# A change to a kernel

A Trainium2 kernel in raw Bass. Each change is traced through the code before it is run; then its result is given, and at the end why.

## The inputs

From the reference program:

~~~python
D_MODEL = 1024
BATCH = 1
SEQ = 2048
DEPTH = 1
DEC_BATCH = 8
DEC_SEQ = 8
PAST_LEN = 16384
PAGE_SIZE = 128
PLE_DIM = 256
MIX_WIDTH = D_MODEL
POOL_WIDTH = MIX_WIDTH // 2
POOL_WINDOWS = (2, 4, 8, 16)
POOL_GROUPS = len(POOL_WINDOWS)
POOL_GROUP_DIM = POOL_WIDTH // POOL_GROUPS
POOL_BUF = max(POOL_WINDOWS) - 1
GLA_VDIM = MIX_WIDTH - POOL_WIDTH
GLA_HEADS = 4
GLA_HEAD_V = GLA_VDIM // GLA_HEADS
GLA_KDIM = GLA_VDIM // 2
GLA_HEAD_K = GLA_KDIM // GLA_HEADS
GLA_GATE_RANK = 16
GLA_GATE_NORMALIZER = 16.0
GLA_CHUNK = 64
D_FF = 2816
CONV_W = 3
CONV_BUF = CONV_W - 1
EPS = 1e-6
SPLIT_IDX = (
    POOL_WIDTH,
    POOL_WIDTH + GLA_KDIM,
    POOL_WIDTH + 2 * GLA_KDIM,
    POOL_WIDTH + 2 * GLA_KDIM + GLA_VDIM,
    POOL_WIDTH + 2 * GLA_KDIM + GLA_VDIM + GLA_GATE_RANK,
)
IN_PROJ_DIM = SPLIT_IDX[-1] + GLA_VDIM
kernel_name = "pool_gla_hybrid_decode_step"
_drawn_inputs = setup_inputs
def setup_inputs(seed: int = 0) -> dict:
    key = jax.random.key(seed)
    ks = list(jax.random.split(key, 32))
    ctr = [0]
    def nrm(shape, scale):
        kk = ks[ctr[0]]
        ctr[0] += 1
        return jax.random.normal(kk, shape, jnp.float32) * scale
    def gain(shape):
        return 1.0 + nrm(shape, 0.02)
    Ld = (DEPTH,)
    return {
        "x_prompt": nrm((BATCH, SEQ, D_MODEL), 1.0),
        "x_sample": nrm((DEC_BATCH, DEC_SEQ, D_MODEL), 1.0),
        "state_pool": nrm(Ld + (DEC_BATCH, POOL_BUF, POOL_WIDTH), 1.0),
        "state_gla": nrm(Ld + (DEC_BATCH, GLA_HEADS, GLA_HEAD_K, GLA_HEAD_V), 1.0),
        "state_conv": nrm(Ld + (DEC_BATCH, CONV_BUF, D_FF), 1.0),
        "p_prompt": nrm(Ld + (BATCH, SEQ, PLE_DIM), 1.0),
        "p_sample": nrm(Ld + (DEC_BATCH, DEC_SEQ, PLE_DIM), 1.0),
        "g_pre_mix": gain(Ld + (D_MODEL,)),
        "w_in": nrm(Ld + (D_MODEL, IN_PROJ_DIM), D_MODEL ** -0.5),
        "w_gk2": nrm(Ld + (GLA_GATE_RANK, GLA_KDIM), GLA_GATE_RANK ** -0.5),
        "b_gk2": nrm(Ld + (GLA_KDIM,), 0.02),
        "w_pool": nrm(Ld + (POOL_GROUPS, POOL_GROUP_DIM, POOL_GROUP_DIM), POOL_GROUP_DIM ** -0.5),
        "pool_scale": gain(Ld + (POOL_WIDTH,)),
        "gla_norm": gain(Ld + (GLA_HEAD_V,)),
        "w_o": nrm(Ld + (MIX_WIDTH, D_MODEL), MIX_WIDTH ** -0.5),
        "g_post_mix": gain(Ld + (D_MODEL,)),
        "g_pre_ffn": gain(Ld + (D_MODEL,)),
        "w_up": nrm(Ld + (D_MODEL, 2 * D_FF), D_MODEL ** -0.5),
        "w_conv": nrm(Ld + (CONV_W, D_FF), CONV_W ** -0.5),
        "b_conv": nrm(Ld + (D_FF,), 0.02),
        "w_down": nrm(Ld + (D_FF, D_MODEL), D_FF ** -0.5),
        "g_post_ffn": gain(Ld + (D_MODEL,)),
        "w_ple": nrm(Ld + (PLE_DIM, D_MODEL), PLE_DIM ** -0.5),
        "w_ple_gate": nrm(Ld + (D_MODEL, D_MODEL), D_MODEL ** -0.5),
    }
def setup_inputs(seed=0):
    import zlib
    import numpy as np
    out = dict(_drawn_inputs(seed))
    spreads = {}
    factors = {'b_gk2': 6.265,
     'pool_scale': 4.401,
     'gla_norm': 6.177,
     'g_post_mix': 3.602,
     'g_pre_ffn': 2.809,
     'b_conv': 5.246,
     'g_post_ffn': 4.94}
    for name, (base, spread) in spreads.items():
        noise = np.random.default_rng([zlib.crc32(name.encode()), seed]).standard_normal(out[name].shape)
        drawn = base * np.exp(spread * noise) if base else spread * noise
        out[name] = __import__('jax').numpy.asarray(drawn.astype(out[name].dtype))
    for name, factor in factors.items():
        out[name] = (out[name] * factor).astype(out[name].dtype)
    return out
~~~

## The kernel

This version passes the check below. Parts that the changes do not touch are left out, as marked.

~~~python
from contextlib import ExitStack
import concourse.bass as bass
from concourse import mybir
F32 = mybir.dt.float32
F32R = mybir.dt.float32r
U8 = mybir.dt.uint8
ALU = mybir.AluOpType
ACT = mybir.ActivationFunctionType
P = 128
D = 1024
KD = D // P
SEQ, NSEQ, SLEN = 2048, 8, 8
# ... lines 13 to 15 left out
HALF = HP + SLEN
T = 2 * HALF
NG = 4
POOLW, POOLG, HIST = 512, 4, 15
WINDOWS = (2, 4, 8, 16)
HEADS, KDIM, VDIM = 4, 64, 128
RANK = 16
FF = 2816
NF = FF // P
PLE = 256
EPS = 1e-6
LN_EXP = "natural_log_exp_and_others"
GATE_NORM = 16.0
ZS = 16 + TOK
ZW = ZS + 2 * 24
LEVELS = (64, 32, 16, 8, 4, 2, 1)
W_IN_COLS = ([768, 896] + [512, 640] + [1024 + P * j for j in range(4)] + [P * j for j in range(4)]
             + [1552 + P * j for j in range(4)])
GLOW_COL = 1536
U_IN, U_O, U_UP, U_DOWN, U_PLE, U_GATE, UNITS = 0, 16, 24, 68, 92, 94, 102
DOWN_PARTS = ((0, 8), (8, 7), (15, 7))
TICKS = 108
OUTS = 92
O_IN, O_O, O_UP, O_DOWN, O_PLE, O_GATE = 0, 16, 24, 68, 76, 84
def tick_of(unit):
    if unit < U_PLE:
        return unit
    if unit < U_GATE:
        return U_PLE + 4 * (unit - U_PLE) + 3
    return unit + 6
class Steps:
    def __init__(self, sem, names):
        self.sem, self.names, self.next = sem, list(names), 0
        assert len(set(self.names)) == len(self.names)
    def did(self, instruction, name):
        assert self.names[self.next] == name, (self.names[self.next], name)
        self.next += 1
        instruction.then_inc(self.sem, 1)
    def at(self, i, name):
        return (i + 1) * len(self.names) + self.names.index(name) + 1
    def before(self, i, name):
        return i * len(self.names) + self.names.index(name) + 1
def staggered(*kinds, n=KD):
    return [f"{kind}{s - d}" for s in range(n + len(kinds) - 1) for d, kind in enumerate(kinds)
            if 0 <= s - d < n]
POOL_ADDS = (1, 3, 4, 6)
POOL_RESTS = (1, 3, 5)
PE_STEPS = (
    ["states_turned", "glow", "gk0", "gk1", "diag", "scores64", "scores32", "scores16", "scores8",
     "scores4", "small4", "v_turned0", "scores2", "small2", "v_turned1", "scores1", "small1",
     "v_small_turned", "kd_turned", "kd_small_turned", "out0", "out1", "out2", "out3", "pool0",
     "out_small", "pool1", "state_small", "pool2", "head0", "pool3", "head1", "head2", "head3",
     "pool_state_turned", "o_half", "p_turned01", "p_turned23",
     "sum_post_ffn"]
)
ACT_STEPS = (
    [f"h_hi{m}" for m in range(KD)]
    + ["pool_history", "conv_state", "glow", "gk_abs", "gk_exp", "gk_log", "decay64", "decay32",
       "decay16", "decay8", "decay4", "v_copied0", "decay2", "v_copied1", "decay1", "v_small",
       "kd_decay", "cum_decay", "kd_copied", "kd_small", "out0", "out1", "u_hi0", "u_hi1", "out2", "silu",
       "out3", "mix_hi0", "u_hi2", "out_small", "mix_hi1", "u_hi3", "out_squares", "mix_hi2",
       "rms_head0", "mix_hi3", "rms_head1", "mix_hi4", "rms_head2", "mix_hi5", "rms_head3", "mix_hi6",
       "mix_hi7", "pool_state", "rms_post_mix0", "rms_post_mix1", "rms_pre_ffn0", "f_hi_h0_0",
       "f_hi_h0_1", "rms_pre_ffn1"]
    + [f"f_hi_h0_{m}" for m in range(2, KD)] + [f"f_hi_h1_{m}" for m in range(KD)]
    + ["p_hi01", "p_hi_small", "p_hi23", "conv_out", "rms_post_ffn"] + [f"x_hi{m}" for m in range(KD)]
)
VEC_STEPS = (
    staggered("h", "h_lo")
    + ["gk_min", "gk", "cumsum0", "cumsum1", "states", "qk", "gap64", "operand64",
       "gap32", "scores_diag", "scores_small_diag", "scores64", "operand32",
       "gap16", "scores32", "operand16", "gap8", "scores16", "operand8", "gap4", "scores8", "operand4",
       "gap2", "scores4", "small4", "operand2", "gap1", "scores2", "small2", "operand1",
       "kd_gap", "scores1", "small1", "kd", "qb", "state0", "edges_scaled", "u_early",
       "u0", "u1", "u2", "u3", "state1", "u_lo0", "u_lo1", "state2", "state3", "mix_lo0", "u_lo2",
       "mix_lo1", "u_lo3", "state_small", "mix_lo2", "out_scaled0", "out_gated0", "mix_lo3",
       "out_scaled1", "out_gated1", "mix_lo4", "out_scaled2", "out_gated2", "mix_lo5",
       "out_scaled3", "out_gated3", "mix_lo6", "mix_lo7", "zeros_mix"]
    + [f"mixed_h{a}_{m}" for a in range(2) for m in range(KD)]
    + [name for a in range(2) for name in staggered(f"f_h{a}_", f"f_lo_h{a}_")
       if name not in [f"f_lo_h{a}_{m}" for m in POOL_RESTS]]
    + ["p_lo01", "p_lo23", "p_lo_small", "zeros_ffn"]
    + [name for name in staggered("ffn", "x_ffn", "x_lo") if name not in [f"x_ffn{m}" for m in POOL_ADDS]]
)
# ... lines 100 to 114 stand in the diff
    with ctx:
        base = [nc.sbuf_base + 31 & ~31]
        top = nc.sbuf_usable_end
        def at(name, shape, dtype, offset):
            return nc.alloc_sbuf_tensor_at(name, shape, dtype, offset=offset)
        def own(name, shape, dtype=F32):
            n = mybir.dt.size(dtype)
            for s in shape[1:]:
                n *= s
            o = base[0]
            base[0] = (o + n + 31) // 32 * 32
            assert base[0] <= top, (name, base[0], top)
            return at(name, shape, dtype, o)
        def region(words):
            o = base[0]
            base[0] += 4 * words
            assert base[0] <= top, (base[0], top)
            return o
        def placed(start, name, shape, dtype, cursor):
            n = 1
            for s in shape[1:]:
                n *= s
            t = at(name, shape, dtype, start + 4 * cursor[0])
            cursor[0] += (n + 7) // 8 * 8
            return t
        ident = own("ident", [P, P])
# ... lines 141 to 152 stand in the diff
        w_glow_hi = own("w_glow_hi", [P, KD * RANK + P], F32R)
        w_glow_lo = own("w_glow_lo", [P, KD * RANK + P], F32R)
        w_pool_hi = own("w_pool_hi", [P, POOLG, P], F32R)
        w_pool_lo = own("w_pool_lo", [P, POOLG, P], F32R)
        z_past = own("z_past", [P, POOLG, 16])
        g_past = own("g_past", [P, 2, NF])
        g_state = own("g_state", [P, 2, 2, NF])
        g_tail = own("g_tail", [P, 2, 2, NF])
        S = own("S", [P, 2, P])
        S_s = own("S_s", [P, 2, 2, P])
        z_in = own("z_in", [P, 2 * HIST * POOLG])
        z_state = own("z_state", [P, 2 * HIST * POOLG])
        started = own("started", [1, 32])
        turned = own("turned", [P, 2, P])
        norm_at = region(2 * T + T)
        squares = at("squares", [P, 2, T], F32, norm_at)
        rms = at("rms", [P, T], F32, norm_at + 4 * 2 * T)
        p_tok = at("p_tok", [P, NG, PLE], F32, norm_at)
        p_small = at("p_small", [16, PLE], F32, norm_at + 4 * 2 * T)
        total = own("total", [P, T])
        xT = own("xT", [P, KD, T])
        stage = [own(f"stage{s}", [P, KD, P]) for s in range(2)]
        w_hi = [own(f"w_hi{s}", [P, KD, P], F32R) for s in range(2)]
        w_lo = [own(f"w_lo{s}", [P, KD, P], F32R) for s in range(2)]
        h_at = region(2 * KD * T)
        h_hi = at("h_hi", [P, KD, T], F32R, h_at)
        h_lo = at("h_lo", [P, KD, T], F32R, h_at + 4 * KD * T)
        ffn_out = at("ffn_out", [P, KD, T], F32, h_at)
        scratch = region(3648)
        c = [0]
        A = placed(scratch, "A", [P, 16, P], F32, c)
        A_s = placed(scratch, "A_s", [SLEN, 8, SLEN], F32, c)
        kd_tok = placed(scratch, "kd_tok", [P, NG, 2, P], F32, c)
        kd_small = placed(scratch, "kd_small", [SLEN, 2, 2 * P], F32, c)
        assert c[0] <= 3648, c
        c = [0]
        gx = placed(scratch, "gx", [P, 2, 268], F32, c)
        cg = placed(scratch, "cg", [P, 2, 266], F32, c)
        yf = placed(scratch, "yf", [P, T], F32, c)
        assert c[0] <= 1600
        normed = placed(scratch, "normed", [P, 2, T], F32, [1600])
        c = [0]
        p_lo = placed(scratch, "p_lo", [P, 2, T], F32R, c)
        p_hi = at("p_hi", [P, 2, T], F32R, scratch + 4 * 1600)
        big = region(2 * NF * T)
        y_hi = at("y_hi", [P, NF, T], F32R, big)
        y_lo = at("y_lo", [P, NF, T], F32R, big + 4 * NF * T)
        c = [0]
        kT = placed(big, "kT", [P, 2, T], F32, c)
        qT = placed(big, "qT", [P, 2, T], F32, c)
        vT = placed(big, "vT", [P, HEADS, T], F32, c)
        ogT = placed(big, "ogT", [P, HEADS, T], F32, c)
        Z = placed(big, "Z", [P, POOLG, ZW], F32, c)
        win_a = placed(big, "win_a", [P, POOLG, ZW], F32, c)
        win_b = placed(big, "win_b", [P, POOLG, ZW], F32, c)
        u_hi = placed(big, "u_hi", [P, 2, T], F32R, c)
        u_lo = placed(big, "u_lo", [P, 2, T], F32R, c)
        cum = placed(big, "cum", [P, 2, T], F32, c)
        gap = placed(big, "gap", [P, 2, T], F32, c)
        opnd = [placed(big, f"opnd{n}", [P, 2, T], F32, c) for n in range(2)]
        v_tok = placed(big, "v_tok", [P, NG, HEADS * P], F32, c)
        v_small = placed(big, "v_small", [SLEN, 2, HEADS * P], F32, c)
        assert c[0] <= 2 * NF * T, c
        queries = [at(f"queries{n}", [P, 2, 2, 2, P], F32, big + 4 * (6 * 2 * T + 3 * POOLG * ZW + n * 2 * T))
                   for n in range(2)]
        outT = at("outT", [P, HEADS, T], F32, big + 4 * 2 * (2 * T))
        out_sq = at("out_sq", [P, HEADS, T], F32, big + 4 * (6 * 2 * T + 2 * POOLG * ZW // 2))
        mixed = at("mixed", [P, KD, T], F32, big)
        c = [0]
        x_tok = placed(big, "x_tok", [P, NG, D], F32, c)
        x_small = placed(big, "x_small", [SLEN, 2, D], F32, c)
        y_tok = placed(big, "y_tok", [P, NG, D], F32, c)
        y_small = placed(big, "y_small", [SLEN, 2, D], F32, c)
        ple = placed(big, "ple", [P, KD, T], F32, c)
        sig = placed(big, "sig", [P, 2, T], F32, c)
        z_state_tok = placed(big, "z_state_tok", [2 * HIST * POOLG, P], F32, c)
        g_state_tok = placed(big, "g_state_tok", [4 * NF, P], F32, c)
        assert c[0] <= 2 * NF * T, c
        x_next = at("x_next", [P, KD, T], F32, big + 4 * (2 * NF * T - KD * T))
        assert c[0] <= 2 * NF * T - KD * T
        raw_at = big + 4 * (NG * D + 2 * D)
        raw_pool = at("raw_pool", [P, POOLG, P], F32, raw_at)
        raw_glow = at("raw_glow", [P, KD, RANK], F32, raw_at + 4 * 512)
        G = [ctx.enter_context(nc.psum_tensor(f"G{n}", [P, 2, 512], F32)) for n in range(2)]
        X = [ctx.enter_context(nc.psum_tensor(f"X{n}", [P, 2, 512], F32)) for n in range(2)]
        def halves(ps):
            return ps[:, :, 0:HALF]
        def split2(ap):
            return ap.rearrange("p (a c) -> p a c", a=2)
        def half(a):
            return slice(HALF * a, HALF * a + HALF)
        def normed_half(m):
            return normed[:, m % 2, half(m // 2 % 2)]
        def group_cols(c):
            return HALF * (c // 2) + P * (c % 2)
        def sem(name):
            return ctx.enter_context(nc.semaphore(name))
        constants_loaded = sem("constants_loaded")
        built = sem("built")
        split_once = sem("split_once")
        staged = [sem(f"staged{s}") for s in range(2)]
        hi_made = sem("hi_made")
        lo_made = sem("lo_made")
        ticks = sem("ticks")
        evacuated = [sem(f"evacuated{n}") for n in range(2)]
        squared = sem("squared")
        summed = sem("summed")
        x_loaded, states_loaded, s_loaded, p_loaded = sem("x_loaded"), sem("states_loaded"), sem("s_loaded"), sem("p_loaded")
        stored_y, stored_pool, stored_gla, stored_conv = sem("stored_y"), sem("stored_pool"), sem("stored_gla"), sem("stored_conv")
        gate_copied, past_in, past_mid = sem("gate_copied"), sem("past_in"), sem("past_mid")
        tap_now, tapped = sem("tap_now"), sem("tapped")
        gelu_made, hidden_hi, hidden_lo = sem("gelu_made"), sem("hidden_hi"), sem("hidden_lo")
        gated, added, y_turned, y_copied = sem("gated"), sem("added"), sem("y_turned"), sem("y_copied")
        last_turned, last_copied, last_packed = sem("last_turned"), sem("last_copied"), sem("last_packed")
        pe_s, act_s, vec_s, pool_s = sem("pe_steps"), sem("act_steps"), sem("vec_steps"), sem("pool_steps")
        pe_, act_, vec_, pool_ = (Steps(pe_s, PE_STEPS), Steps(act_s, ACT_STEPS),
                                  Steps(vec_s, VEC_STEPS), Steps(pool_s, POOL_STEPS))
        x_turned, x_moved = sem("x_turned"), sem("x_moved")
        x_summed, x_rms = sem("x_summed"), sem("x_rms")
        logs = sem("logs")
        passed = sem("passed")
        credited = sem("credited")
        def tick(i, n):
            return i * TICKS + (n + 3)
        def evac(i, o):
            return evacuated[o % 2], i * (OUTS // 2) + (o // 2 + 2)
        def f_lo_done(i, a, m):
            name = f"f_lo_h{a}_{m}"
            return (pool_s, pool_.at(i, name)) if m in POOL_RESTS else (vec_s, vec_.at(i, name))
        def level_view(t, h, side=None):
            w = HALF if h <= 4 else HP
            v = t[:, :, :].rearrange("p d (a c) -> p (d a) c", a=2)[:, :, 0:w]
            v = v.rearrange("p s (n w) -> p s n w", w=2 * h)
            return v if side is None else v[:, :, :, h * side:h * side + h]
        block = ctx.enter_context(nc.Block())
        @block.sync
        def _(sp):
            def one(units, n):
                return units[bass.ds(n, 1), :, :, :].rearrange("o p k c -> (o p) k c")
            def load_unit(i, n, src, parts=KD):
                sp.wait_ge(lo_made, i * UNITS + (n + 1))
                sp.sem_inc(passed, 1)
                sp.dma_start(stage[n_mod(n)][:, 0:parts, :], src).then_inc(staged[n_mod(n)], 16)
            def n_mod(n):
                return n % 2 if isinstance(n, int) else n_parity[0]
            n_parity = [0]
            def load_x(tile, groups, small):
                for g in groups:
                    xp = x_prompt[0, bass.ds(tile * TOK + g * P, P), :]
                    sp.dma_start(x_tok[:, g, :], xp).then_inc(x_loaded, 16)
                if small:
                    xs = x_sample.rearrange("b s d -> s b d")[:, bass.ds(tile * 2, 2), :]
                    sp.dma_start(x_small[:, :, :], xs).then_inc(x_loaded, 16)
                    zs = state_pool[0].rearrange("b t (g c) -> (b t g) c", g=POOLG)
                    sp.dma_start(z_state_tok[:, :], zs[bass.ds(tile * 120, 120), :]).then_inc(states_loaded, 16)
                    gs = state_conv[0].rearrange("b t (f c) -> (b t f) c", f=NF)
                    sp.dma_start(g_state_tok[:, :], gs[bass.ds(tile * 88, 88), :]).then_inc(states_loaded, 16)
            load_x(0, range(NG), True)
            n = [0]
            def constant(dst, src):
                sp.dma_start(dst, src).then_inc(constants_loaded, 16)
                n[0] += 16
            with nc.allow_non_contiguous_dma(reason="small vectors, once"):
# ... lines 316 to 329 stand in the diff
                sp.wait_ge(stored_gla, i * 16 + 16)
                sg = state_gla[0].rearrange("b (d h) k v -> (h k) b d v", h=2)
                sp.dma_start(S_s[:, :, :, :], sg[:, bass.ds(i * 2, 2), :, :]).then_inc(s_loaded, 16)
                for m in range(1, 16):
                    load_unit(i, m, w_in_units[m])
                with sp.Fori(0, KD // 2) as j:
                    for r in range(2):
                        n_parity[0] = r
                        load_unit(i, j * 2 + (U_O + r), one(w_o_units, j * 2 + r))
                sp.wait_ge(act_s, act_.at(i, "pool_state"))
                sp.dma_start(pool_sample[0].rearrange("b t (g c) -> (b t g) c", g=POOLG)
                             [bass.ds(i * 120, 120), :], turned[0:120, 0, :]).then_inc(stored_pool, 16)
                sp.wait_ge(vec_s, vec_.at(i, "state_small"))
                so = gla_sample[0].rearrange("b (d h) k v -> (h k) b d v", h=2)
                sp.dma_start(so[:, bass.ds(i * 2, 2), :, :], S_s[:, :, :, :]).then_inc(stored_gla, 16)
                for r in range(2):
                    load_unit(i, U_UP + r, w_up_units[r])
                for r in range(2):
                    load_unit(i, U_UP + 2 + r, w_up_units[2 + r])
                sp.wait_ge(vec_s, vec_.at(i, f"f_h1_{KD - 1}"))
                pp = p_prompt[0, 0, bass.ds(i * TOK, TOK), :].rearrange("(g p) d -> p g d", p=P)
                sp.dma_start(p_tok[:, :, :], pp).then_inc(p_loaded, 16)
                ps = p_sample[0].rearrange("b s d -> (b s) d")[bass.ds(i * 16, 16), :]
                sp.dma_start(p_small[:, :], ps).then_inc(p_loaded, 16)
                with sp.Fori(2, NF) as f:
                    for r in range(2):
                        n_parity[0] = r
                        load_unit(i, f * 2 + (U_UP + r), one(w_up_units, f * 2 + r))
                with sp.Fori(0, KD // 2) as j:
                    for r in range(6):
                        n_parity[0] = r % 2
                        first, parts = DOWN_PARTS[r % 3]
                        load_unit(i, j * 6 + (U_DOWN + r),
                                  one(w_down_units, j * 2 + r // 3)[:, first:first + parts, :], parts)
                sp.wait_ge(act_s, act_.at(i, "conv_out"))
                sp.dma_start(conv_sample[0].rearrange("b t (f c) -> (b t f) c", f=NF)
                             [bass.ds(i * 88, 88), :], turned[0:88, 1, :]).then_inc(stored_conv, 16)
                for m in range(2):
                    sp.wait_ge(lo_made, i * UNITS + (U_PLE + m + 1))
                    dst = stage[m][:, :, :].rearrange("p (k c) d -> p k (c d)", k=2)
                    sp.dma_start(dst, w_ple_units[m])\
                      .then_inc(staged[m], 16)
                sp.wait_ge(ticks, tick(i, U_PLE - 1))
                sp.sem_inc(passed, 1)
                after = (i + 1) % TILES
                load_x(after, (0, 1), False)
                load_unit(i, U_GATE, w_gate_units[0])
                load_x(after, (2, 3), True)
                with sp.Fori(0, KD // 2 - 1) as j:
                    for r in (1, 2):
                        n_parity[0] = r % 2
                        load_unit(i, j * 2 + (U_GATE + r), one(w_gate_units, j * 2 + r))
                load_unit(i, U_GATE + KD - 1, w_gate_units[KD - 1])
                load_unit(i, UNITS, w_in_units[0])
                sp.wait_ge(y_copied, i * 8 + 16)
                yp = y_prompt[0, bass.ds(i * TOK, TOK), :].rearrange("(g p) d -> p g d", p=P)
                sp.dma_start(yp, y_tok[:, :, :]).then_inc(stored_y, 16)
                ys = y_sample.rearrange("b s d -> s b d")[:, bass.ds(i * 2, 2), :]
                sp.dma_start(ys, y_small[:, :, :]).then_inc(stored_y, 16)
            sp.wait_ge(vec_s, vec_.at(TILES - 1, "state3"))
            sp.dma_start(gla_prompt[0, 0].rearrange("(d h) k v -> (h k) d v", h=2), S[:, :, :]).then_inc(stored_gla, 16)
            sp.wait_ge(last_copied, 1)
            sp.dma_start(pool_prompt[0, 0].rearrange("t (g c) -> (t g) c", g=POOLG),
                         turned[0:60, 0, :]).then_inc(stored_pool, 16)
            sp.wait_ge(last_copied, 2)
            sp.dma_start(conv_prompt[0, 0].rearrange("t (f c) -> (t f) c", f=NF),
                         turned[0:44, 1, :]).then_inc(stored_conv, 16)
            sp.wait_ge(states_loaded, TILES * 32 + 32)
            sp.wait_ge(stored_y, TILES * 32 + 32)
            sp.wait_ge(stored_pool, TILES * 16 + 32)
            sp.wait_ge(stored_gla, TILES * 16 + 32)
            sp.wait_ge(stored_conv, TILES * 16 + 32)
        @block.gpsimd
        def _(pool):
            n = [0]
            def build(instruction):
                n[0] += 1
                instruction.then_inc(built, 1)
                pool.wait_ge(built, n[0])
            build(pool.memset(ones[:, :], 1.0))
            build(pool.memset(ident[:, :], 0.0))
            build(pool.affine_select(out=ident[:, :], in_=ident[:, :], compare_op=ALU.not_equal, fill=1.0,
                                     base=0, pattern=[[-1, P]], channel_multiplier=1))
            sel = rms
            for n_level, h in enumerate(LEVELS):
                m = sel[:, 0:64].rearrange("p (n h) -> p n h", h=h)
                build(pool.memset(sel[:, 0:64], 1.0))
                build(pool.affine_select(out=m, in_=m, compare_op=ALU.is_ge, fill=0.0, base=0,
                                         pattern=[[-2 * h, 64 // h], [0, h]], channel_multiplier=1))
                build(pool.affine_select(out=m, in_=m, compare_op=ALU.is_ge, fill=0.0, base=h - 1,
# ... lines 420 to 422 left out
            for a in range(2):
                for first in (0, P, HP):
                    build(pool.memset(keep[:, a * HALF + first:a * HALF + first + 1], 0.0))
            build(pool.memset(eps[:, :], EPS))
            for g, w in enumerate(WINDOWS):
# ... lines 428 to 436 left out
            with pool.Fori(0, TILES) as i:
# ... lines 438 to 449 left out
                for k, w in enumerate(WINDOWS):
# ... lines 451 to 456 left out
                pool_.did(pool.tensor_copy(z_state[:, :].rearrange("p (s t g) -> p s t g", s=2, g=POOLG), tail),
# ... lines 458 to 461 left out
                for g, w in enumerate(WINDOWS):
# ... lines 463 to 495 left out
            pool.tensor_copy(z_state[:, 0:60].rearrange("p (t g) -> p t g", g=POOLG),
                             z_past[:, :, 1:16].rearrange("p g t -> p t g")).then_inc(last_packed, 1)
        @block.scalar
        def _(act):
# ... lines 500 to 523 left out
            def square(src, i, n):
                act.wait_ge(summed, i * SQUARES + (n + 1))
                dst = squares[:, n % 2 if isinstance(n, int) else parity[0], :]
                act.activation(dst if len(src.shape) == 2 else split2(dst), src, ACT.Square).then_inc(squared, 1)
# ... lines 528 to 540 left out
            act.wait_ge(constants_loaded, 16 * CONSTANTS)
# ... lines 542 to 549 left out
            with act.Fori(0, TILES) as i:
# ... lines 551 to 555 left out
                act_.did(act.activation(z_in[:, :], X[0][:, 0, 0:2 * HIST * POOLG], ACT.Copy), "pool_history")
# ... lines 557 to 561 left out
                def extras(s):
                    if s == 1:
                        for d in range(2):
                            act.wait_ge(pe_s, pe_.at(i, f"gk{d}"))
                            last = act.activation(split2(opnd[0][:, d, :]), halves(X[d]), ACT.Abs,
                                                  bias=bias_gk[:, d:d + 1])
# ... lines 568 to 626 left out
                def pool_split(g):
                    act.wait_ge(pe_s, pe_.at(i, f"pool{g}"))
                    act_.did(act.activation(split2(h_hi[:, g, :]), halves(X[1]), ACT.Copy,
                                            scale=scale_pool[:, g:g + 1]), f"mix_hi{g}")
# ... lines 631 to 726 left out
                def ffn_block(f, last=False):
# ... lines 728 to 735 left out
                    act.activation(cg[:, :, :], gx[:, :, 2:268], ACT.Identity,
                                   scale=taps[:, 2, bass.ds(f, 1)], bias=bias_conv[:, bass.ds(f, 1)])\
# ... lines 738 to 846 left out
        def _(dve):
# ... lines 848 to 859 left out
            def own(i, name):
                dve.wait_ge(vec_s, vec_.at(i, name))
# ... lines 862 to 875 left out
            for n, (s_, value) in enumerate(starts):
# ... lines 877 to 881 left out
            dve.wait_ge(constants_loaded, 16 * CONSTANTS)
# ... lines 883 to 888 left out
            with dve.Fori(0, TILES) as i:
                def scaled(m, x, gain, name, before, ready=None):
# ... lines 891 to 895 left out
                    step(dve.scalar_tensor_tensor(normed[:, m % 2, :], x[:, m, :], gains[:, gain, m:m + 1],
# ... lines 897 to 909 left out
                def gap_step(h):
                    v = level_view(cum, h)
                    mid = v[:, :, :, h - 1:h].broadcast_to(list(v.shape))
# ... lines 913 to 965 left out
                def extras(s):
                    if s == 1:
                        dve.wait_ge(act_s, act_.at(i, "gk_abs"))
                        for d in range(2):
                            last = dve.tensor_scalar(split2(gap[:, d, :]), halves(X[d]), bias_gk[:, d:d + 1], 0.0,
# ... lines 971 to 979 left out
                    if s == 2:
# ... lines 981 to 986 left out
                        for q in range(2):
                            last = dve.tensor_copy(Z[:, :, ZS + 24 * q + 1:ZS + 24 * q + 16],
                                                   z_in[:, 60 * q:60 * q + 60].rearrange("p (t g) -> p g t", g=POOLG))
# ... lines 990 to 1046 left out
                def pooled():
                    dve.wait_ge(pool_s, pool_.at(i, "window16"))
                    for w_, first in ((win_a, 0), (win_b, 1)):
                        early = w_[:, first:POOLG:2, 16:32]
                        last = dve.tensor_tensor(early, early, edge[:, first:POOLG:2, :], ALU.mult)
                    step(last, "edges_scaled")
                    own(i, "edges_scaled")
                    for w_, first in ((win_a, 0), (win_b, 1)):
                        early = w_[:, first:POOLG:2, 16:32]
                        last = dve.tensor_tensor(early, early, Z[:, first:POOLG:2, 16:32], ALU.subtract)
                    step(last, "u_early")
                    for g, w in enumerate(WINDOWS):
# ... lines 1059 to 1069 left out
                def pool_rest(g):
                    dve.wait_ge(act_s, act_.at(i, f"mix_hi{g}"))
                    step(dve.scalar_tensor_tensor(split2(h_lo[:, g, :]), halves(X[1]), scale_pool[:, g:g + 1],
# ... lines 1073 to 1093 left out
                for h in range(HEADS + 1):
                    if h < HEADS:
                        dve.wait_ge(act_s, act_.at(i, f"rms_head{h}"))
                        step(dve.scalar_tensor_tensor(outT[:, h, :], outT[:, h, :], gain_head[:, 0:1],
# ... lines 1098 to 1114 left out
                def norm_mixed(a):
                    dve.wait_ge(act_s, act_.at(i, f"rms_post_mix{a}"))
                    for m in range(KD):
                        step(dve.scalar_tensor_tensor(mixed[:, m, half(a)], mixed[:, m, half(a)],
                                                      gains[:, 1, m:m + 1], rms[:, half(a)],
                                                      ALU.mult, ALU.mult), f"mixed_h{a}_{m}")
                def norm_x(a):
                    for s in range(KD + 1):
                        if s < KD:
# ... lines 1124 to 1131 left out
                            step(dve.scalar_tensor_tensor(normed_half(s), xT[:, s, half(a)],
                                                          gains[:, 2, s:s + 1], rms[:, half(a)],
# ... lines 1134 to 1146 left out
                def ffn_block(f, last=False):
# ... lines 1148 to 1151 left out
                    for t in (1, 0):
                        dve.scalar_tensor_tensor(cg[:, :, :], gx[:, :, t:t + 266], taps[:, t, bass.ds(f, 1)], cg[:, :, :],
# ... lines 1154 to 1198 left out
                for s in range(KD + 2):
# ... lines 1200 to 1203 left out
                    if s < KD:
                        step(dve.scalar_tensor_tensor(ffn_out[:, s, :], ffn_out[:, s, :], gains[:, 3, s:s + 1],
# ... lines 1206 to 1240 left out
        def _(pe):
# ... lines 1242 to 1247 left out
            def product(ps, lhs_hi, lhs_lo, rhs_hi, rhs_lo, start=True, stop=True):
                for n, (l, r) in enumerate(((lhs_hi, rhs_hi), (lhs_lo, rhs_hi), (lhs_hi, rhs_lo))):
# ... lines 1250 to 1253 left out
            def product_half(ps, a, lhs_hi, lhs_lo, rhs_hi, rhs_lo, start, stop):
                for n, (l, r) in enumerate(((lhs_hi, rhs_hi), (lhs_lo, rhs_hi), (lhs_hi, rhs_lo))):
# ... lines 1256 to 1264 left out
            def unit(i, n, s, o, hi, lo, first=0, parts=KD, start=True, stop=True, ready=None):
# ... lines 1266 to 1268 left out
                for k in range(parts):
                    if ready:
                        pe.wait_ge(vec_s, vec_.at(i, ready(k)))
                    last = product(G[o[0]], w_hi[s][:, k, :], w_lo[s][:, k, :], hi[:, first + k, :],
                                   lo[:, first + k, :], start and k == 0, stop and k == parts - 1)
# ... lines 1274 to 1313 left out
            with pe.Fori(0, TILES) as i:
# ... lines 1315 to 1521 left out
                for s in range(2):
                    for k in range(KD):
                        if s == 0:
                            pe.wait_ge(*f_lo_done(i, 1, k))
                        last = half_block(s, k, 1)
                    last.then_inc(ticks, 1)
                with pe.Fori(0, NF - 1) as f:
                    for r in (2, 3):
                        unit(i, f * 2 + (U_UP + r), r % 2, (r % 2, f + ((O_UP + r) // 2 + 1)), h_hi, h_lo)
                pe.wait_ge(p_loaded, i * 32 + 32)
                use(i, 0, vec_, "p_lo_small")
                use(i, 1, act_, "conv_out")
                for n in range(2):
                    for b in range(2):
                        for k in range(2):
                            last = turn(X[n][:, b, P * k:P * k + P], p_tok[:, 2 * n + b, P * k:P * k + P])
                    if n == 0:
                        for k in range(2):
                            last = turn(X[0][:, 0, 256 + 16 * k:272 + 16 * k], p_small[:, P * k:P * k + P], 16)
                    else:
                        pe.wait_ge(past_mid, i * (2 * NF) + (2 * NF + 2))
                        last = turn(X[1][0:88, 0, 256:256 + P], g_tail[:, :, :, :].rearrange("p s t f -> p (s t f)"))
                    pe_.did(last, f"p_turned{'01' if n == 0 else '23'}")
                pe.wait_ge(hidden_lo, i * NF + (NF - 1))
                pe.sem_inc(passed, 1)
                with pe.Fori(0, KD // 2) as j:
                    for r in range(6):
                        first, parts = DOWN_PARTS[r % 3]
                        if r == 2:
                            pe.wait_ge(hidden_lo, i * NF + NF)
                        unit(i, j * 6 + (U_DOWN + r), r % 2, (r // 3, j + (O_DOWN // 2 + 1)), y_hi, y_lo,
                             first, parts, r % 3 == 0, r % 3 == 2)
                use(i, 0, act_, "rms_post_ffn")
                for m in range(KD):
                    s, q = m // 4, m % 4
                    if q == 0:
                        pe.wait_ge(lo_made, i * UNITS + (U_PLE + s + 3))
                    if m == 1:
                        pe.wait_ge(summed, i * SQUARES + (SQUARES + 2))
                        pe_.did(ones_sum(0, total), "sum_post_ffn")
                    pair, free = out_of(O_PLE + m)
                    pe.wait_ge(evacuated[pair], i * (OUTS // 2) + free)
                    for k in range(2):
                        last = product(G[pair], w_hi[s][:, 4 * k + q, :], w_lo[s][:, 4 * k + q, :],
                                       p_hi[:, k, :], p_lo[:, k, :], k == 0, k == 1)
                    last.then_inc(ticks, 1)
                def turn_y(r):
                    pe.wait_ge(added, i * KD + (r + 1))
                    if r < KD - 1:
                        pe.wait_ge(squared, (i + 1) * SQUARES + (r + 2))
                    x = r % 2
                    block_ = sig[:, x, :]
                    for c in range(NG):
                        turn(X[x][:, 0, P * c:P * c + P], block_[:, group_cols(c):group_cols(c) + P])
                    for a in range(2):
                        last = turn(X[x][0:SLEN, 1, P * a:P * a + P], block_[:, HALF * a + HP:HALF * a + HALF])
                    last.then_inc(y_turned, 1)
                unit_pair(i, U_GATE, O_GATE, h_hi, h_lo, lambda k: f"x_lo{k}")
                for x in range(2):
                    steps, n = drained[x]
                    pe.wait_ge(steps.sem, steps.at(i, n))
                pe.sem_inc(passed, 1)
                pe.wait_ge(x_loaded, (i + 2) * (16 * (NG + 1)))
                turn_x(0, 1)
                turn_x(1, 0)
                pe.wait_ge(squared, (i + 1) * SQUARES + 1)
                turn_x(2, 1)
                turn_y(0)
                for m in range(2, KD):
                    unit(i, U_GATE + m, m % 2, out_of(O_GATE + m), h_hi, h_lo)
                    pe.wait_ge(y_copied, i * 8 + (m + 7))
                    if m < KD - 1:
                        turn_x(m + 1, m % 2)
                    else:
                        pe.wait_ge(summed, (i + 1) * SQUARES + (8 + 2))
                        ones_sum(1, total).then_inc(x_summed, 1)
                    turn_y(m - 1)
                pe.wait_ge(x_rms, i + 2)
                turn_y(7)
            pe.wait_ge(y_copied, TILES * 8 + 8)
# ... lines 1602 to 1610 stand in the diff
    import numpy as _np
    import concourse.bacc as _bacc
    from concourse.bass_utils import run_bass_kernel_spmd as _run
    def units(w, cols, width=P):
        w = _np.asarray(w)[0]
        k = w.shape[0] // P
        return _np.stack([w[:, c:c + width].reshape(k, P, width).transpose(1, 0, 2) for c in cols])
    inputs = dict(inputs)
    inputs["w_in_units"] = units(inputs["w_in"], W_IN_COLS)
    inputs["w_glow"] = units(inputs["w_in"], [GLOW_COL], RANK)[0]
    inputs["w_o_units"] = units(inputs["w_o"], [P * m for m in range(KD)])
    inputs["w_up_units"] = units(inputs["w_up"], [P * f + FF * (1 - r) for f in range(NF) for r in range(2)])
# ... lines 1623 to 1628 stand in the diff
        a = _np.ascontiguousarray(inputs[name])
        arrays[f"in_{name}_dram"] = a
        args.append(nc.dram_tensor(f"in_{name}_dram", a.shape, F32, kind="ExternalInput").ap())
    for n, shape in enumerate(_OUTS):
        args.append(nc.dram_tensor(f"out_{n}_dram", shape, F32, kind="ExternalOutput").ap())
    hybrid_layer(nc, *args)
    r = _run(nc, [arrays], core_ids=[0])
    return tuple(r.results[0][f"out_{n}_dram"] for n in range(len(_OUTS)))
~~~

## The check

Each version is built for the chip and then run in the instruction-level simulator with its race detector on. The run must end, and the outputs must be finite and agree with the reference within bounds. A version can fail by a data race, a semaphore race, a deadlock, NaN or inf, wrong values, a read of memory that it has not written, or a refusal by the build. The simulator fills memory that was never written with NaN and refuses most reads of bytes that still belong to an earlier tile. The race detector takes semaphore waits and drains, with what follows from them, as order. Queue order serves between TensorE's matmuls and transposes, except in the row-tile case below; on another engine it does not order a compute instruction's write after an earlier compute instruction's read, whatever the distance. It also counts as data races, when nothing orders them, two engines on one PSUM bank and 32-partition quadrant, reads included; two matmuls from different row tiles of one tiling mode into one bank and quadrant; and two Pool instructions in which different Q7 cores both read or both write the same 16 partitions, the cores being counted from each operand's start partition. A wait on an engine's compute instruction covers its earlier compute instructions. Most reads of SBUF or PSUM bytes last written under another tensor's name are refused, padding included.

## Change 1, to the kernel above

~~~diff
--- before.py
+++ after.py
@@ -100,15 +100,15 @@
 POOL_STEPS = ["query_zeros", "window2", "window4", "window8", "window16", "z_tail", "z_history", "z_edges"] + [
     f"x_mixed_h{a}_{m}" for a in range(2) for m in range(KD)] + [
     f"f_lo_h{a}_{m}" for a in range(2) for m in POOL_RESTS] + [f"x_ffn{m}" for m in POOL_ADDS]
-CONSTANTS = 14
+CONSTANTS = 4
+VECTORS = 152
 BUILT = 3 + 4 * len(LEVELS) + 7 + 1 + 4 + (1 + 3 + 7 + 15) + 3 + 2
 HEAD_BANKS = (0, 0, 1, 0)
 LAG = 3
 CHAIN = 10
 SQ_MIX, SQ_HALVES, SQ_X, SQ_FFN, SQUARES = 8, 14, 18, 34, 42
 def hybrid_layer(nc, x_prompt, x_sample, state_pool, state_gla, state_conv, p_prompt, p_sample,
-                 g_pre_mix, w_in_units, w_glow, w_gk2, b_gk2, w_pool, pool_scale, gla_norm, w_o_units,
-                 g_post_mix, g_pre_ffn, w_up_units, w_conv, b_conv, w_down_units, g_post_ffn, w_ple_units,
+                 vectors_in, w_in_units, w_glow, w_gk2, w_pool, w_o_units, w_up_units, w_down_units, w_ple_units,
                  w_gate_units, y_prompt, y_sample, pool_prompt, gla_prompt, conv_prompt, pool_sample, gla_sample,
                  conv_sample):
     ctx = ExitStack()
@@ -141,12 +141,14 @@
         ones = own("ones", [P, P])
         masks = own("masks", [P, len(LEVELS), 64], U8)
         keep = own("keep", [P, T])
-        gains = own("gains", [P, 4, KD])
-        bias_gk = own("bias_gk", [P, 2])
-        scale_pool = own("scale_pool", [P, POOLG])
-        gain_head = own("gain_head", [P, 1])
-        taps = own("taps", [P, 3, NF])
-        bias_conv = own("bias_conv", [P, NF])
+        vectors = own("vectors", [P, VECTORS])
+        vectors_at = base[0] - (4 * VECTORS + 31) // 32 * 32
+        gains = at("gains", [P, 4, KD], F32, vectors_at)
+        taps = at("taps", [P, 3, NF], F32, vectors_at + 4 * 32)
+        bias_conv = at("bias_conv", [P, NF], F32, vectors_at + 4 * 104)
+        scale_pool = at("scale_pool", [P, POOLG], F32, vectors_at + 4 * 128)
+        bias_gk = at("bias_gk", [P, 2], F32, vectors_at + 4 * 136)
+        gain_head = at("gain_head", [P, 1], F32, vectors_at + 4 * 144)
         eps = own("eps", [P, 1])
         edge = own("edge", [P, POOLG, 16])
         w_gk = own("w_gk", [RANK, 2 * P])
@@ -316,14 +318,7 @@
                 constant(raw_glow[:, :, :], w_glow)
                 constant(raw_pool[:, :, :], w_pool[0].rearrange("g c d -> c g d"))
                 constant(w_gk[:, :], w_gk2[0])
-                for m, g in enumerate((g_pre_mix, g_post_mix, g_pre_ffn, g_post_ffn)):
-                    constant(gains[:, m, :], g[0].rearrange("(k p) -> p k", p=P))
-                constant(bias_gk[:, :], b_gk2[0].rearrange("(k p) -> p k", p=P))
-                constant(scale_pool[:, :], pool_scale[0].rearrange("(k p) -> p k", p=P))
-                constant(gain_head[:, :], gla_norm[0].rearrange("(k p) -> p k", p=P))
-                for m in range(3):
-                    constant(taps[:, m, :], w_conv[0, m].rearrange("(k p) -> p k", p=P))
-                constant(bias_conv[:, :], b_conv[0].rearrange("(k p) -> p k", p=P))
+                constant(vectors[:, :], vectors_in)
             assert n[0] == 16 * CONSTANTS
             load_unit(0, 0, w_in_units[0])
             with sp.Fori(0, TILES) as i:
@@ -1602,9 +1597,9 @@
             pe.wait_ge(last_packed, 1)
             turn(X[0][0:60, 0, 0:P], z_state[:, 0:60]).then_inc(last_turned, 1)
             turn(X[1][0:44, 0, 0:P], g_past[:, :, :].rearrange("p t f -> p (t f)")).then_inc(last_turned, 1)
-_INS = ['x_prompt', 'x_sample', 'state_pool', 'state_gla', 'state_conv', 'p_prompt', 'p_sample', 'g_pre_mix',
-        'w_in_units', 'w_glow', 'w_gk2', 'b_gk2', 'w_pool', 'pool_scale', 'gla_norm', 'w_o_units', 'g_post_mix',
-        'g_pre_ffn', 'w_up_units', 'w_conv', 'b_conv', 'w_down_units', 'g_post_ffn', 'w_ple_units', 'w_gate_units']
+_INS = ['x_prompt', 'x_sample', 'state_pool', 'state_gla', 'state_conv', 'p_prompt', 'p_sample', 'vectors',
+        'w_in_units', 'w_glow', 'w_gk2', 'w_pool', 'w_o_units', 'w_up_units', 'w_down_units', 'w_ple_units',
+        'w_gate_units']
 _OUTS = [(1, SEQ, D), (NSEQ, SLEN, D), (1, 1, HIST, POOLW), (1, 1, HEADS, KDIM, VDIM), (1, 1, 2, FF),
          (1, NSEQ, HIST, POOLW), (1, NSEQ, HEADS, KDIM, VDIM), (1, NSEQ, 2, FF)]
 def kernel(**inputs):
@@ -1623,6 +1618,12 @@
     inputs["w_down_units"] = units(inputs["w_down"], [P * m for m in range(KD)])
     inputs["w_ple_units"] = units(inputs["w_ple"], [0, 512], 512)
     inputs["w_gate_units"] = units(inputs["w_ple_gate"], [P * m for m in range(KD)])
+    vectors = _np.zeros((P, VECTORS), _np.float32)
+    for first, name in ((0, "g_pre_mix"), (8, "g_post_mix"), (16, "g_pre_ffn"), (24, "g_post_ffn"), (32, "w_conv"),
+                        (104, "b_conv"), (128, "pool_scale"), (136, "b_gk2"), (144, "gla_norm")):
+        columns = _np.asarray(inputs[name]).reshape(-1, P).T
+        vectors[:, first:first + columns.shape[1]] = columns
+    inputs["vectors"] = vectors
     nc = _bacc.Bacc("TRN2", target_bir_lowering=False, num_devices=1)
     arrays, args = {}, []
     for name in _INS:
~~~

### Trace

1. The diff, hunk by hunk.
- Constants: `CONSTANTS` goes from 14 to 4, and `VECTORS = 152` is new. The signature of `hybrid_layer` loses nine vector arguments and gains `vectors_in`.
- SBUF: six `own` tensors (`gains`, `bias_gk`, `scale_pool`, `gain_head`, `taps`, `bias_conv`) become `at` views over one `own("vectors", [P, VECTORS])`.
- Sync queue: ten `constant(...)` loads become one, `constant(vectors[:, :], vectors_in)`, on semaphore `constants_loaded`.
- `_INS`: the names follow the signature.
- Host: a `[128, 152]` array `vectors` is packed.

2. Does the count still match? Before, the loads were 3 (`raw_glow`, `raw_pool`, `w_gk`) + 4 gains + 1 + 1 + 1 + 3 taps + 1 = 14. Now they are 3 + 1 = 4, so n[0] = 64 = 16 * 4 and the assert holds. The waits are `act.wait_ge(constants_loaded, 16 * CONSTANTS)` and the same on `dve`, both now 64. A DMA completion adds 16 in parts, and only the full total shows that all the data landed. 64 is the full total of every DMA on this semaphore, so no partial sum can meet the wait.

3. Is `vectors_at` the true start of `vectors`? `own` takes o (a multiple of 32), n = 152 * 4 = 608 = 19 * 32, and base becomes o + 608. `base[0] - (608 + 31) // 32 * 32` = o + 608 - 608 = o. The start is right.

4. Do the views stay inside and apart? In words:
- `gains` 4 * 8 = 32: 0..31.
- `taps` 3 * 22 = 66: 32..97.
- `bias_conv` 22: 104..125.
- `scale_pool` 4: 128..131.
- `bias_gk` 2: 136..137.
- `gain_head` 1: 144.
None overlaps another, all end below 152, and every byte offset (128, 416, 512, 544, 576) is a multiple of 32, hence of 4.

5. Do the host columns land there? `reshape(-1, P).T` puts element k * 128 + p at row p, column k, which is the old `(k p) -> p k`. Each gain gives 8 columns at 0, 8, 16 and 24, in the old order pre_mix, post_mix, pre_ffn, post_ffn. `w_conv` (1, 3, 2816) gives 66 rows of 128, and row m * 22 + k matches `taps[:, m, k]`. `b_conv` gives 22, `pool_scale` 512/128 = 4, `b_gk2` 256/128 = 2, `gla_norm` 128/128 = 1. The values are right byte for byte, with zeros in the gaps.

6. Do the arguments line up? `_INS` after `p_sample` reads vectors, w_in_units, w_glow, w_gk2, w_pool, w_o_units, w_up_units, w_down_units, w_ple_units, w_gate_units, then the outputs follow. The signature has `vectors_in` and the same nine in the same order. `inputs["vectors"]` is set before the loop over `_INS`. No positional slip.

7. Is the new DMA legal? The destination is `[128, 152]` SBUF F32 and the source `[128, 152]` DRAM F32, with dim 0 stepping partitions and a contiguous last dim. It is issued from SP without a cast. 128 rows over 16 engines is a handful of descriptors each, far below 65,535. Nothing refuses it.

8. Space: the six old tensors took 128 + 32 + 32 + 32 + 288 (264 rounded) + 96 (88 rounded) = 608 bytes. The new tensor takes 608. The total does not move, so every later offset stays.

9. Who writes the bytes that the engines read, and under which name? The only printed write to this area is now `constant(vectors[:, :], vectors_in)`, whose destination is the tensor named `vectors`. The `gains`, `taps`, `bias_conv`, `scale_pool`, `bias_gk` and `gain_head` writes were all removed in the same hunk. The readers keep the other names: `gains[:, gain, m:m + 1]` in `scaled`, `bias=bias_gk[:, d:d + 1]` on ScalarE, `scale=scale_pool[:, g:g + 1]`, `gain_head[:, 0:1]`, `taps[:, 2, bass.ds(f, 1)]` and `bias=bias_conv[:, bass.ds(f, 1)]`. Each of those is a separate tensor made by `nc.alloc_sbuf_tensor_at(name, ...)`, not a slice of `vectors`.

10. Is that access allowed? The check states that most reads of bytes last written under another tensor's name are refused, padding included. Bytes o..o+607 were last written as `vectors`, while `gains` covers o..o+127 under its own name. The chip would see the same bytes and give right numbers, yet the stated rule concerns the name. The printed aliasing elsewhere should be compared: `squares`, `rms`, `p_tok`, and `ffn_out` over `h_hi`. For `ple` weights the sync code writes `stage[m][:, :, :].rearrange(...)`, a view of the same tensor, and the mask builder uses `sel = rms`, the same object. Those views keep one name from writer to reader; the new lines do not.

11. Could some unprinted line rewrite `gains` under its own name first? Lines 542 to 549 and 883 to 888, between the constant wait and the loop, are left out. The diff does not touch them, and in the earlier version the DMAs alone filled `gains`, so no second writer was needed. No printed line writes these names.

12. When is the first such read? In tile 0, VectorE runs `scaled` for m = 0 ("h0" opens `VEC_STEPS`). Its `scalar_tensor_tensor` takes `gains[:, gain, 0:1]`, a `[P, 1]` scalar operand at words 0..31 of the area. `bias_gk` on ScalarE comes later, at "gk_abs". Is a race met earlier? The write is ordered with it by `dve.wait_ge(constants_loaded, 16 * CONSTANTS)`, so the data is complete and nothing races. The read fails on ownership alone, on every schedule.

13. Weighing: counts, offsets, packing, argument order, space and ordering all close. The one fault is certain: `gains` is read over bytes whose last writer is `vectors`. The forecast is a refused read in the first tile's norm step, ahead of any comparison of values.

Verdict before the run: it reads memory that it has not written, or goes out of bounds (chance of passing: 4 in 100).

### Result

The version read memory that it had not written, or went out of bounds.

~~~text
RuntimeError: Attempt to read data for sbuf tensor gains_54 (id: 11) accessed memory that's potentially conflicting with
  - vectors_53 (line 119, 
~~~

## Trying a fix

Steps 9 and 10 found it: `gains_54` (id 11) is the separate tensor read at the start of the area, and `vectors_53`, allocated by the call at line 119, is the name the load wrote. The message is cut after that line number.

~~~diff
--- before.py
+++ after.py
@@ -143,11 +143,10 @@
         keep = own("keep", [P, T])
         vectors = own("vectors", [P, VECTORS])
-        vectors_at = base[0] - (4 * VECTORS + 31) // 32 * 32
-        gains = at("gains", [P, 4, KD], F32, vectors_at)
-        taps = at("taps", [P, 3, NF], F32, vectors_at + 4 * 32)
-        bias_conv = at("bias_conv", [P, NF], F32, vectors_at + 4 * 104)
-        scale_pool = at("scale_pool", [P, POOLG], F32, vectors_at + 4 * 128)
-        bias_gk = at("bias_gk", [P, 2], F32, vectors_at + 4 * 136)
-        gain_head = at("gain_head", [P, 1], F32, vectors_at + 4 * 144)
+        gains = vectors[:, 0:32].rearrange("p (g k) -> p g k", g=4)
+        taps = vectors[:, 32:98].rearrange("p (t f) -> p t f", t=3)
+        bias_conv = vectors[:, 104:126]
+        scale_pool = vectors[:, 128:132]
+        bias_gk = vectors[:, 136:138]
+        gain_head = vectors[:, 144:145]
         eps = own("eps", [P, 1])
         edge = own("edge", [P, POOLG, 16])
~~~

All six names become access patterns of `vectors`, so writer and readers share one tensor; the single load, the count of 4 and the 608 bytes stay. The column ranges match the host packing. The remaining risk is indexing a sliced pattern again, with `bass.ds(f, 1)` for `taps` and `bias_conv`, or a left-out line that needs a tensor; printed code already slices rearranged patterns that way, so a pass is likely. Chance of passing: 91 in 100.

The patched version passed the check.

The run confirms that slices of `vectors` are accepted under all six names, with `bass.ds(f, 1)` on `taps` and `bias_conv` too; the patched version was not run on a chip. The patch only quiets the check: addresses, bytes, load and waits are those of the failing version. It adds no order and gives up nothing; the single load of change 1 stays. No other printed place shows the slip.

## Why change 1 failed

The rule that decides comes from the check's text: most reads of bytes last written under another tensor's name are refused. Before the change each vector was an `own` tensor, loaded and read under its one name.

Only the checker objects: the offsets are right, and both engines wait for 64, the full count of the four loads, at which the Trainium skill's DMA page says all data has landed. A chip run of the failing version: not run.

The trace in hindsight. The trace's verdict was right. Steps 9 and 10 decided it. Recounted and holding: 3 + 1 = 4 loads, 64, 608 bytes before and after, the column map up to 144, the argument order.

Step 1 is false in "ten `constant(...)` loads become one": the diff removes 4 + 1 + 1 + 1 + 3 + 1 = 11 loads, which is also what step 2's sum of 14 with 3 kept implies. The verdict does not rest on it.

Step 11 rested on left-out lines; the refusal settles that nothing rewrote the read bytes of `gains` under its own name. Step 12's first reader, and with it the place that step 13 forecasts, is an inference that the message does not confirm. The patched version bears out the steps on counts, offsets and packing: with the same bytes at the same places, the outputs agreed with the reference.

To carry over. When several loads are merged into one tensor, check that every reader takes a slice of that tensor; most reads through a second `alloc_sbuf_tensor_at` tensor of bytes last written under the first one's name are refused by this check even where addresses and waits are right.
